# A change to a kernel

A Trainium2 kernel in raw Bass for eight cores. Each change is traced through the code before it is run; then its result is given, and at the end why.

## The reference

~~~python
import math
import jax, jax.numpy as jnp
from jax import lax
import numpy as np
D_MODEL = 4096
BATCH = 4
SEQ = 4096
DEPTH = 1
HEAD_DIM = 128
N_Q_HEADS = 16
N_KV_HEADS = 4
GQA_GROUP = N_Q_HEADS // N_KV_HEADS
ATTN_W = N_Q_HEADS * HEAD_DIM
KV_W = N_KV_HEADS * HEAD_DIM
WINDOW = 128
BLOCK = 128
N_BUCKETS = 32
MAX_DISTANCE = 128
GMLP_HEADS = 16
GMLP_HEAD_DIM = 128
GMLP_W = GMLP_HEADS * GMLP_HEAD_DIM
CHUNK = 128
MIX_W = ATTN_W + GMLP_W
IN_W = ATTN_W + 2 * KV_W + 2 * GMLP_W
D_FF = 4 * D_MODEL
EPS = 1e-6
NEG = -1e30
kernel_name = "hybrid_window_gqa_gmlp_block"
def rmsnorm(x, g):
    xf = x.astype(jnp.float32)
    y = xf * lax.rsqrt(jnp.mean(xf * xf, axis=-1, keepdims=True) + EPS)
    return (y * g.astype(jnp.float32)).astype(x.dtype)
def t5_bucket(rel):
    nb = N_BUCKETS // 2
    max_exact = nb // 2
    ret = (rel > 0).astype(np.int32) * nb
    n = np.abs(rel)
    large = max_exact + (np.log(np.maximum(n, 1).astype(np.float32) / max_exact)
                         / math.log(MAX_DISTANCE / max_exact) * (nb - max_exact)).astype(np.int32)
    large = np.minimum(large, nb - 1)
    return ret + np.where(n < max_exact, n, large)
def band_layout(seq):
    nblk = seq // BLOCK
    a = np.arange(BLOCK)[:, None]
    s = np.arange(3 * BLOCK)[None, :]
    rel = s - BLOCK - a
    blk = np.arange(nblk)[:, None, None]
    k_pos = (blk - 1) * BLOCK + s[None]
    valid = (k_pos >= 0) & (k_pos < seq) & (np.abs(rel)[None] <= WINDOW)
    return rel, valid
def banded(t, nblk):
    B, _, H, D = t.shape
    tp = jnp.pad(t, ((0, 0), (BLOCK, BLOCK), (0, 0), (0, 0)))
    tb = tp.reshape(B, nblk + 2, BLOCK, H, D)
    return jnp.concatenate([tb[:, :-2], tb[:, 1:-1], tb[:, 2:]], axis=2)
def windowed_gqa(q, k, v, q_gain, k_gain, rel_bias, sink):
    B, S, _ = q.shape
    nblk = S // BLOCK
    q = rmsnorm(q.reshape(B, S, N_Q_HEADS, HEAD_DIM), q_gain)
    k = rmsnorm(k.reshape(B, S, N_KV_HEADS, HEAD_DIM), k_gain)
    v = v.reshape(B, S, N_KV_HEADS, HEAD_DIM)
    qb = q.reshape(B, nblk, BLOCK, N_KV_HEADS, GQA_GROUP, HEAD_DIM)
    kb = banded(k, nblk)
    vb = banded(v, nblk)
    rel, valid = band_layout(S)
    bias = rel_bias[jnp.asarray(t5_bucket(rel))]
    bias = jnp.transpose(bias, (2, 0, 1)).reshape(N_KV_HEADS, GQA_GROUP, BLOCK, 3 * BLOCK)
    s = jnp.einsum('bnqkgd,bnskd->bnkgqs', qb, kb).astype(jnp.float32) * (HEAD_DIM ** -0.5)
    s = jnp.where(jnp.asarray(valid)[None, :, None, None], s + bias.astype(jnp.float32), NEG)
    sink_l = sink.astype(jnp.float32).reshape(N_KV_HEADS, GQA_GROUP)[:, :, None, None]
    m = jnp.maximum(jnp.max(s, axis=-1, keepdims=True), sink_l)
    p = jnp.exp(s - m)
    p = p / (jnp.sum(p, axis=-1, keepdims=True) + jnp.exp(sink_l - m))
    o = jnp.einsum('bnkgqs,bnskd->bnqkgd', p.astype(v.dtype), vb)
    return o.reshape(B, S, ATTN_W)
def spatial_gating(u, v, v_gain, w_s, b_s):
    B, S, _ = u.shape
    nchunk = S // CHUNK
    u = jax.nn.gelu(u)
    v = rmsnorm(jax.nn.gelu(v), v_gain)
    vc = v.reshape(B, nchunk, CHUNK, GMLP_HEADS, GMLP_HEAD_DIM)
    sv = jnp.einsum('hts,bcshd->bcthd', w_s, vc) + b_s.T[None, None, :, :, None]
    return u * sv.reshape(B, S, GMLP_W)
def setup_inputs(seed: int = 0) -> dict:
    key = jax.random.key(seed)
    ks = jax.random.split(key, 16)
    f = jnp.float32
    L = DEPTH
    nrm = lambda k, shape, sc: jax.random.normal(k, shape, f) * sc
    return {
        "x": nrm(ks[0], (BATCH, SEQ, D_MODEL), 1.0),
        "norm1": 1.0 + nrm(ks[1], (L, D_MODEL), 0.02),
        "w_in": nrm(ks[2], (L, D_MODEL, IN_W), D_MODEL ** -0.5),
        "q_gain": 1.0 + nrm(ks[3], (L, HEAD_DIM), 0.02),
        "k_gain": 1.0 + nrm(ks[4], (L, HEAD_DIM), 0.02),
        "rel_bias": nrm(ks[5], (N_BUCKETS, N_Q_HEADS), 0.5),
        "attn_sink": nrm(ks[6], (L, N_Q_HEADS), 0.5),
        "attn_out_gain": 1.0 + nrm(ks[7], (L, ATTN_W), 0.02),
        "gmlp_v_gain": 1.0 + nrm(ks[8], (L, GMLP_W), 0.02),
        "gmlp_w_s": nrm(ks[9], (L, GMLP_HEADS, CHUNK, CHUNK), CHUNK ** -0.5),
        "gmlp_b_s": 1.0 + nrm(ks[10], (L, GMLP_HEADS, CHUNK), 0.1),
        "gmlp_out_gain": 1.0 + nrm(ks[11], (L, GMLP_W), 0.02),
        "w_out": nrm(ks[12], (L, MIX_W, D_MODEL), MIX_W ** -0.5),
        "norm2": 1.0 + nrm(ks[13], (L, D_MODEL), 0.02),
        "w1": nrm(ks[14], (L, D_MODEL, D_FF), D_MODEL ** -0.5),
        "w2": nrm(ks[15], (L, D_FF, D_MODEL), D_FF ** -0.5),
    }
def reference(x, norm1, w_in, q_gain, k_gain, rel_bias, attn_sink, attn_out_gain,
              gmlp_v_gain, gmlp_w_s, gmlp_b_s, gmlp_out_gain, w_out, norm2, w1, w2):
    o_k = ATTN_W
    o_v = o_k + KV_W
    o_u = o_v + KV_W
    o_g = o_u + GMLP_W
    for l in range(DEPTH):
        h = rmsnorm(x, norm1[l])
        z = jnp.einsum('bsd,de->bse', h, w_in[l])
        a = windowed_gqa(z[..., :o_k], z[..., o_k:o_v], z[..., o_v:o_u],
                         q_gain[l], k_gain[l], rel_bias, attn_sink[l])
        g = spatial_gating(z[..., o_u:o_g], z[..., o_g:], gmlp_v_gain[l],
                           gmlp_w_s[l], gmlp_b_s[l])
        mix = jnp.concatenate([rmsnorm(a, attn_out_gain[l]), rmsnorm(g, gmlp_out_gain[l])], axis=-1)
        x = x + jnp.einsum('bse,ed->bsd', mix, w_out[l])
        h = rmsnorm(x, norm2[l])
        hid = jnp.square(jax.nn.relu(jnp.einsum('bsd,df->bsf', h, w1[l])))
        x = x + jnp.einsum('bsf,fd->bsd', hid, w2[l])
    return x
~~~

## The kernel

This version passes the check below.

~~~python
import math
import os
from functools import reduce
import numpy as np
import concourse.bass as bass
import concourse.mybir as mybir
from concourse.bass_utils import run_bass_kernel_spmd
F32 = mybir.dt.float32
BF16 = mybir.dt.bfloat16
U8 = mybir.dt.uint8
AF = mybir.ActivationFunctionType
ALU = mybir.AluOpType
AX = mybir.AxisListType
DTSZ = {F32: 4, BF16: 2, U8: 1}
D = 4096
NCORE = 8
TOK_CORE = 2048
NTILE = 4
TB = 4
TT = 512
IN_W = 7168
D_FF = 16384
EPS = 1e-6
O_K, O_V, O_U, O_G = 2048, 2560, 3072, 5120
NSLOT = 5
SLOT_B = 8192
OFF_P = 0
OFF_Q = OFF_P + 32768
OFF_H = OFF_Q + 32768
OFF_R = OFF_H + 8192
OFF_X1 = OFF_R + 16384
OFF_SLOTS = OFF_X1 + 65536
OFF_Z = OFF_SLOTS + NSLOT * SLOT_B
OFF_RS2 = OFF_Z + 8192
OFF_SAVE = OFF_RS2 + 2048
OFF_GT = OFF_SAVE + 4096
OFF_ONES = OFF_GT + 512
OFF_ONEB = OFF_ONES + 512
OFF_SMALL = OFF_ONEB + 256
ARENA = OFF_SMALL + 2 * 256
X_KT = OFF_X1
X_V = X_KT + 6144
X_EX = X_V + 6144
X_PT = X_EX + 8192
X_T = X_PT + 6144
X_E = X_T + 7 * 2048
def _prod(s):
    return reduce(lambda a, b: a * b, s, 1)
class Op:
    __slots__ = ("eng", "fn", "is_dma", "chan", "deps", "signal", "tick", "idx", "dval")
    def __init__(self, eng, fn, is_dma, chan):
        self.eng = eng
        self.fn = fn
        self.is_dma = is_dma
        self.chan = chan
        self.deps = {}
        self.signal = False
        self.tick = 0
        self.dval = 0
class Cell:
    __slots__ = ("w", "dw", "r", "dr")
    def __init__(self):
        self.w = {}
        self.dw = []
        self.r = {}
        self.dr = []
class Sched:
    ENGS = ("pe", "act", "dve", "pool", "sp")
    def __init__(self):
        self.ops = {e: [] for e in self.ENGS}
        self.cells = {}
        self.chan_last = {}
        self.chan_count = {}
        self.nops = 0
    @staticmethod
    def _cells(ap):
        name = ap.tensor.name
        if name == "arena":
            cs = 256
        elif name == "psum":
            cs = 2048
        else:
            return ()
        esz = DTSZ[ap.dtype]
        pstep = tuple(ap.ap)[0][0]
        off = int(ap.offset)
        if pstep > 0:
            off = off % pstep
        lo = off * esz
        hi = lo + esz
        for step, cnt in tuple(ap.ap)[1:]:
            if step >= 0:
                hi += step * (cnt - 1) * esz
            else:
                lo += step * (cnt - 1) * esz
        return [(name, c) for c in range(lo // cs, (hi - 1) // cs + 1)]
    def add(self, eng, fn, reads=(), writes=(), chan=None, after=()):
        is_dma = chan is not None
        op = Op(eng, fn, is_dma, chan)
        deps = op.deps
        def dep(o, raw):
            if o is op:
                return
            if o.is_dma:
                deps[o] = True
                return
            same = (o.eng == eng)
            if same and not is_dma and eng == "pe":
                return
            deps[o] = True
        rcells = []
        for ap in reads:
            rcells.extend(self._cells(ap))
        wcells = []
        for ap in writes:
            wcells.extend(self._cells(ap))
        for key in rcells:
            st = self.cells.get(key)
            if st is None:
                st = self.cells[key] = Cell()
            for o in st.w.values():
                dep(o, True)
            for o in st.dw:
                dep(o, True)
        for key in wcells:
            st = self.cells.get(key)
            if st is None:
                st = self.cells[key] = Cell()
            for o in st.r.values():
                dep(o, False)
            for o in st.dr:
                dep(o, False)
            for o in st.w.values():
                dep(o, False)
            for o in st.dw:
                dep(o, False)
        for o in after:
            dep(o, True)
        if is_dma:
            prev = self.chan_last.get(chan)
            if prev is not None:
                deps[prev] = True
            self.chan_last[chan] = op
            n = self.chan_count.get(chan, 0) + 1
            self.chan_count[chan] = n
            op.dval = 16 * n
        for o in deps:
            if not o.is_dma:
                o.signal = True
        for key in rcells:
            st = self.cells[key]
            if is_dma:
                st.dr.append(op)
            else:
                st.r[eng] = op
        for key in wcells:
            st = self.cells[key]
            if st.r or st.dr:
                st.r = {}
                st.dr = []
                st.dw = []
            if is_dma:
                st.dw.append(op)
            else:
                st.w[eng] = op
        self.ops[eng].append(op)
        self.nops += 1
        return op
    def emit(self, nc, block, sems, chan_sems):
        for e in self.ENGS:
            t = 0
            for op in self.ops[e]:
                if op.signal and not op.is_dma:
                    t += 1
                    op.tick = t
        def run(eng_name, engine):
            waited = {}
            for op in self.ops[eng_name]:
                need = {}
                for o in op.deps:
                    if o.is_dma:
                        s, v = chan_sems[o.chan], o.dval
                    else:
                        s, v = sems[o.eng], o.tick
                    if waited.get(s, 0) >= v:
                        continue
                    if need.get(s, (None, 0))[1] < v:
                        need[s] = (s, v)
                for s, v in need.values():
                    engine.wait_ge(s, v)
                    waited[s] = v
                if op.fn is None:
                    continue
                ins = op.fn(engine)
                if op.is_dma:
                    ins.then_inc(chan_sems[op.chan], 16)
                elif op.signal:
                    ins.then_inc(sems[op.eng], 1)
        block.tensor(lambda e: run("pe", e))
        block.scalar(lambda e: run("act", e))
        block.vector(lambda e: run("dve", e))
        block.gpsimd(lambda e: run("pool", e))
        block.sync(lambda e: run("sp", e))
def build_program():
    nc = bass.Bass("TRN2", target_bir_lowering=False)
    xn_d = nc.dram_tensor("xn", [NTILE, 128, 32, 640], F32, kind="ExternalInput").ap()
    xl_d = nc.dram_tensor("xl", [128, 32, 128], F32, kind="ExternalInput").ap()
    edge_d = nc.dram_tensor("edge", [128, 2], F32, kind="ExternalInput").ap()
    eb_d = nc.dram_tensor("eb", [128, 4, 1536], F32, kind="ExternalInput").ap()
    valid_d = nc.dram_tensor("valid", [128, 384], F32, kind="ExternalInput").ap()
    gt_d = nc.dram_tensor("gt", [128, 128], F32, kind="ExternalInput").ap()
    sink_d = nc.dram_tensor("attn_sink", [1, 16], F32, kind="ExternalInput").ap()
    bs_d = nc.dram_tensor("bs", [1, 2048], F32, kind="ExternalInput").ap()
    ws_d = nc.dram_tensor("gmlp_w_s", [128, 2048], F32, kind="ExternalInput").ap()
    w_in_d = nc.dram_tensor("w_in", [56, 128, 4096], F32, kind="ExternalInput").ap()
    w_out_d = nc.dram_tensor("w_out", [32, 128, 4096], F32, kind="ExternalInput").ap()
    w1_d = nc.dram_tensor("w1", [128, 128, 4096], F32, kind="ExternalInput").ap()
    w2_d = nc.dram_tensor("w2", [128, 128, 4096], F32, kind="ExternalInput").ap()
    y_d = nc.dram_tensor("y", [NTILE, 128, 32, 512], F32, kind="ExternalOutput").ap()
    e_d = nc.dram_tensor("escr", [128, 4, 1536], F32).ap()
    arena = nc.alloc_sbuf_tensor("arena", [128, ARENA], U8)
    psum = nc.alloc_psum_tensor("psum", [128, 4096], F32)
    def V(off, dt, *shape):
        n = _prod(shape) * DTSZ[dt]
        ap = arena[:, off:off + n].bitcast(dt)
        if len(shape) == 2:
            ap = ap.rearrange("p (a b) -> p a b", b=shape[1])
        elif len(shape) == 3:
            ap = ap.rearrange("p (a b c) -> p a b c", b=shape[1], c=shape[2])
        return ap
    PQ = [V(OFF_P, BF16, 32, 512), V(OFF_Q, BF16, 32, 512)]
    HAL = V(OFF_H, BF16, 32, 128)
    hid = [V(OFF_R + i * 8192, BF16, 8, 512) for i in range(2)]
    wsT = V(OFF_R, BF16, 16, 128)
    bbc = V(OFF_R + 4096, F32, 16, 128)
    sinkr = V(OFF_R + 12288, BF16, 4, 512)
    x1 = V(OFF_X1, F32, 32, 512)
    slots = [OFF_SLOTS + i * SLOT_B for i in range(NSLOT)]
    Z = [V(OFF_Z + i * 2048, F32, 512) for i in range(4)]
    rs2 = V(OFF_RS2, F32, 512)
    savK = V(OFF_SAVE, BF16, 4, 256)
    savV = V(OFF_SAVE + 2048, BF16, 2, 512)
    GT = V(OFF_GT, F32, 128)
    g1T = GT[:, 0:32]
    g2T = GT[:, 32:64]
    aogT = GT[:, 64:80]
    gogT = GT[:, 80:96]
    vgT = GT[:, 96:112]
    kg = GT[:, 113:114]
    ones32 = V(OFF_ONES, F32, 128)
    ones16 = V(OFF_ONEB, BF16, 128)
    SM = V(OFF_SMALL, F32, 64)
    SM2 = V(OFF_SMALL + 256, F32, 64)
    edge = SM[:, 0:2]
    epsc = SM[:, 2:3]
    qgs = SM[:, 3:4]
    sinkc = SM[:, 16:32]
    ssv = SM2[:, 0:16]
    rv4 = SM2[:, 16:20]
    sv4 = SM2[:, 20:24]
    kT = V(X_KT, BF16, 4, 768)
    vS = V(X_V, BF16, 6, 512)
    EX = [V(X_EX + i * 2048, F32, 512) for i in range(4)]
    PT = [V(X_PT + i * 3072, BF16, 3, 512) for i in range(2)]
    XT = [V(X_T + i * 2048, F32, 512) for i in range(7)]
    E = V(X_E, F32, 4, 3, 512)
    S = Sched()
    def pbank(b):
        return psum[:, b * 512:(b + 1) * 512]
    bank_ctr = [0]
    def bank():
        b = bank_ctr[0] % 8
        bank_ctr[0] += 1
        return pbank(b)
    aux_ctr = [0]
    def aux():
        b = 4 + aux_ctr[0] % 4
        aux_ctr[0] += 1
        return pbank(b)
    def mm(out, lhsT, rhs, start, stop, skip=False):
        return S.add("pe", lambda e: e.matmul(out, lhsT, rhs, start=start, stop=stop, skip_group_check=skip),
                     reads=[lhsT, rhs], writes=[out])
    def act(out, in_, func, scale=None, bias=None, accum=None):
        kw = {}
        rd = [in_]
        wr = [out]
        if scale is not None:
            kw["scale"] = scale
            if not isinstance(scale, float):
                rd.append(scale)
        if bias is not None:
            kw["bias"] = bias
            if not isinstance(bias, float):
                rd.append(bias)
        if accum is not None:
            kw["accum_out"] = accum
            wr.append(accum)
        return S.add("act", lambda e: e.activation(out, in_, func, **kw), reads=rd, writes=wr)
    def tt(out, in0, in1, op, eng="dve"):
        return S.add(eng, lambda e: e.tensor_tensor(out, in0, in1, op), reads=[in0, in1], writes=[out])
    def ts(out, in0, s1, s2, op0, op1=None, eng="dve"):
        rd = [in0] + [s for s in (s1, s2) if s is not None and not isinstance(s, float)]
        if op1 is None:
            return S.add(eng, lambda e: e.tensor_scalar(out, in0, s1, s2, op0), reads=rd, writes=[out])
        return S.add(eng, lambda e: e.tensor_scalar(out, in0, s1, s2, op0, op1), reads=rd, writes=[out])
    def stt(out, in0, scalar, in1, op0, op1, eng="dve"):
        rd = [in0, in1] + ([] if isinstance(scalar, float) else [scalar])
        return S.add(eng, lambda e: e.scalar_tensor_tensor(out, in0, scalar, in1, op0, op1), reads=rd, writes=[out])
    def red(out, in_, eng="dve"):
        return S.add(eng, lambda e: e.tensor_reduce(out, in_, AX.X, ALU.add), reads=[in_], writes=[out])
    def cp(out, in_, eng="dve"):
        return S.add(eng, lambda e: e.tensor_copy(out, in_), reads=[in_], writes=[out])
    def mset(out, val, eng="dve"):
        return S.add(eng, lambda e: e.memset(out, val), reads=[], writes=[out])
    sp_ctr = [0]
    def dma_sp(out, in_, after=()):
        ch = "sp%d" % (sp_ctr[0] % 8)
        sp_ctr[0] += 1
        return S.add("sp", lambda e: e.dma_start(out=out, in_=in_), reads=[in_], writes=[out], chan=ch, after=after)
    slot_ctr = [0]
    def load_slot(src, kcs, cols):
        i = slot_ctr[0] % NSLOT
        hold = {1: x_ld[2:3], 2: x_ld[5:6], 3: x_ld[7:8]}.get(slot_ctr[0], ())
        slot_ctr[0] += 1
        flat = V(slots[i], BF16, 4096)
        S.add("pool", lambda e: e.dma_start(out=flat, in_=src), reads=[], writes=[flat], chan="w%d" % i, after=hold)
        return V(slots[i], BF16, kcs, cols)
    def bc(ap, n):
        p, a = ap.shape[0], ap.shape[1]
        return ap.unsqueeze(2).to_broadcast([p, a, n])
    def bcm(ap, n):
        p, a = ap.shape[0], ap.shape[1]
        return ap.unsqueeze(1).to_broadcast([p, n, a])
    def v3(ap, b=128):
        return ap.rearrange("p (a b) -> p a b", b=b)
    now = [0]
    later = []
    seq = [0]
    def at(dt, fn):
        seq[0] += 1
        later.append((now[0] + dt, seq[0], fn))
    def tick():
        now[0] += 1
        while True:
            due = [q for q in later if q[0] <= now[0]]
            if not due:
                return
            q = min(due)
            later.remove(q)
            q[2]()
    def flush():
        while later:
            now[0] = min(q[0] for q in later) - 1
            tick()
    def invroot(out, in_, mean):
        act(out, in_, AF.Ln, scale=float(mean), bias=epsc)
        act(out, out, AF.Exp, scale=-0.5)
    mset(ones32, 1.0)
    mset(ones16, 1.0)
    mset(epsc, EPS)
    dma_sp(GT, gt_d)
    x_ld = [dma_sp(x1[:, g * 4:(g + 1) * 4, :], xn_d[0, :, g * 4:(g + 1) * 4, 0:512]) for g in range(8)]
    def norm_own(t, dst, xsrc):
        acc, sq = Z[3], Z[2]
        steps = []
        def chunk(k):
            xc = xsrc(k)
            act(sq, xc, AF.Square)
            if k == 0:
                cp(acc, sq)
            else:
                tt(acc, acc, sq, ALU.add)
            ts(dst[:, k, :], xc, g1T[:, k:k + 1], None, ALU.mult)
        def root():
            b = bank()
            mm(b, ones32, acc, True, True)
            invroot(acc, b, 1.0 / D)
        def scale(k):
            tt(dst[:, k, :], dst[:, k, :], acc, ALU.mult)
        for k in range(32):
            steps.append(lambda k=k: chunk(k))
        steps.append(root)
        for k in range(32):
            steps.append(lambda k=k: scale(k))
        return steps
    def norm_halo(src, dst, bk):
        acc, sq = Z[3], Z[2]
        steps = []
        def fetch(g):
            dma_sp(v3(Z[g % 2]), src[:, g * 4:(g + 1) * 4, :])
        def chunk(g):
            xc = Z[g % 2]
            if g < 7:
                fetch(g + 1)
            act(sq, xc, AF.Square)
            if g == 0:
                cp(acc, sq)
            else:
                tt(acc, acc, sq, ALU.add)
            tt(dst[:, g * 4:(g + 1) * 4, :], v3(xc), bc(g1T[:, g * 4:(g + 1) * 4], 128), ALU.mult)
        def root():
            b = bk()
            for i in range(4):
                mm(b[:, 0:128], ones32, acc[:, i * 128:(i + 1) * 128], i == 0, i == 3)
            invroot(acc[:, 0:128], b[:, 0:128], 1.0 / D)
        def scale(g):
            d = dst[:, g * 8:(g + 1) * 8, :]
            tt(d, d, bcm(acc[:, 0:128], 8), ALU.mult)
        steps.append(lambda: fetch(0))
        for g in range(8):
            steps.append(lambda g=g: chunk(g))
        steps.append(root)
        for g in range(4):
            steps.append(lambda g=g: scale(g))
        return steps
    hL = V(OFF_Q + 16384, BF16, 32, 128)
    for k in range(32):
        act(Z[k % 4], x1[:, k, :], AF.Square)
        mm(pbank(7), ones32, Z[k % 4], k == 0, k == 31)
        ts(PQ[0][:, k, :], x1[:, k, :], g1T[:, k:k + 1], None, ALU.mult)
    invroot(rs2, pbank(7), 1.0 / D)
    for k in range(32):
        tt(PQ[0][:, k, :], PQ[0][:, k, :], rs2, ALU.mult)
    dma_sp(edge, edge_d)
    ts(qgs, GT[:, 112:113], float(128 ** -0.5), None, ALU.mult)
    vmask = V(OFF_SAVE, F32, 384)
    idm = V(OFF_SAVE + 1536, F32, 128)
    S.add("pool", lambda e: e.memset(idm, 0.0), writes=[idm])
    S.add("pool", lambda e: e.affine_select(out=idm, in_=idm, pattern=[[-1, 128]], compare_op=ALU.not_equal,
                                            fill=1.0, base=0, channel_multiplier=1), reads=[idm], writes=[idm])
    sk = V(OFF_SAVE + 2048, F32, 16)
    skh = V(OFF_SAVE + 2304, BF16, 16)
    skf = V(OFF_SAVE + 2560, F32, 16)
    dma_sp(sk, sink_d[0:1, :].to_broadcast([128, 16]))
    dma_sp(vmask, valid_d)
    def sink_rows():
        act(sk, sk, AF.Exp)
        for r in range(3):
            cp(skh, sk)
            cp(skf, skh)
            if r == 0:
                ts(sinkc, skf, idm[:, 0:1], None, ALU.mult)
            else:
                stt(sinkc, skf, idm[:, r:r + 1], sinkc, ALU.mult, ALU.add)
            if r < 2:
                tt(sk, sk, skf, ALU.subtract)
    e_wr = []
    def band_factor(kv):
        eb = E[:, kv]
        dma_sp(eb.rearrange("p a b -> p (a b)"), eb_d[:, kv, :])
        act(eb, eb, AF.Exp)
        for j in range(3):
            tt(v3(eb[:, j, :]), v3(eb[:, j, :]), bcm(vmask[:, j * 128:(j + 1) * 128], 4), ALU.mult)
        e_wr.append(dma_sp(e_d[:, kv, :], eb.rearrange("p a b -> p (a b)")))
    last_stores = []
    for t in range(NTILE):
        hA = PQ[t % 2]
        mix = PQ[(t + 1) % 2]
        h2 = hA
        win = [0]
        def next_in(kcs, cols):
            s = load_slot(w_in_d[win[0]], kcs, cols)
            win[0] += 1
            return s
        rn = [0]
        def head_norm(b, n, outs, gain, tm):
            sq = XT[rn[0] % 3][:, 0:n]
            r = XT[3 + rn[0] % 3][:, 0:n]
            sb = pbank(6 + rn[0] % 2)[:, 0:n]
            rn[0] += 1
            act(sq, b[:, 0:n], AF.Square)
            def fin():
                mm(sb, ones32, sq, True, True)
                invroot(r, sb, 1.0 / 128)
                for o, c0, c1 in outs:
                    stt(o, b[:, c0:c1], gain, r[:, c0:c1], ALU.mult, ALU.mult)
            at(tm, fin)
        cc = [0]
        def pair_banks():
            c = cc[0] % 3
            cc[0] += 1
            return [pbank(2 * c), pbank(2 * c + 1)]
        def save_edge():
            cp(savK, kT[:, :, 512:768])
            cp(savV, vS[:, 4:6, :])
        def keys():
            win[0] = 0
            for c in range(2):
                bks = pair_banks()
                xb = pair_banks() if t == 0 else None
                for kh in range(2):
                    sl = next_in(16, 256)
                    for f in range(2):
                        for dc in range(16):
                            k = kh * 16 + dc
                            w = sl[:, dc, f * 128:(f + 1) * 128]
                            mm(bks[f][:, 0:384], w, hA[:, k, 128:512], k == 0, k == 31)
                            mm(bks[f][:, 384:512], w, HAL[:, k, :], False, k == 31, True)
                            if t == 0:
                                mm(xb[f][:, 0:128], w, hL[:, k, :], k == 0, k == 31)
                                mm(xb[f][:, 128:256], w, hA[:, k, 0:128], False, k == 31, True)
                            if dc % 8 == 7:
                                tick()
                        if kh == 1:
                            kv = c * 2 + f
                            head_norm(bks[f], 512, [(kT[:, kv, 256:768], 0, 512)], kg, 2)
                            if t == 0:
                                head_norm(xb[f], 256, [(kT[:, kv, 0:256], 0, 256)], kg, 2)
            if t > 0:
                cp(kT[:, :, 0:256], savK)
                cp(vS[:, 0:2, :], savV)
        def values():
            win[0] = 4
            if t == 0:
                flush()
                vb = [(0, lambda k: hL[:, k, :]), (1, lambda k: hA[:, k, 0:128])]
            else:
                vb = []
            vb += [(b + 1, (lambda k, b=b: hA[:, k, b * 128:(b + 1) * 128])) for b in (1, 2, 3)]
            vb.append((5, lambda k: HAL[:, k, :]))
            base = (cc[0] % 3) * 2
            cc[0] += 2 if t else 3
            vbk = [pbank((base + i) % 6) for i in range(len(vb))]
            for ks in range(4):
                sl = next_in(8, 512)
                for i, (blk, lf) in enumerate(vb):
                    for dc in range(8):
                        k = ks * 8 + dc
                        mm(vbk[i], lf(k), sl[:, dc, :], k == 0, k == 31)
                    tick()
                    if ks == 3:
                        act(vS[:, blk, :], vbk[i], AF.Copy)
        def queries():
            win[0] = 8
            for c in range(8):
                bks = pair_banks()
                for kh in range(2):
                    sl = next_in(16, 256)
                    for f in range(2):
                        for dc in range(16):
                            k = kh * 16 + dc
                            mm(bks[f], sl[:, dc, f * 128:(f + 1) * 128], hA[:, k, :], k == 0, k == 31)
                            if dc % 8 == 7:
                                tick()
                        if kh == 1:
                            head_norm(bks[f], 512, [(mix[:, c * 2 + f, :], 0, 512)], qgs, 2)
                if c == 0 and t > 0:
                    save_edge()
                if c == 1:
                    S.add("pool", lambda e: e.dma_start(out=wsT.rearrange("p a b -> p (a b)"), in_=ws_d),
                          reads=[], writes=[wsT], chan="ws")
                    dma_sp(bbc.rearrange("p a b -> p (a b)"), bs_d[0:1, :].to_broadcast([128, 2048]))
                    if t == 0:
                        sink_rows()
                    cp(sinkr.rearrange("p a (h q) -> p (a h) q", q=128), bc(sinkc, 128))
                    for kv in range(4 if t > 0 else 0):
                        dma_sp(E[:, kv].rearrange("p a b -> p (a b)"), e_d[:, kv, :], after=e_wr)
        if t == 0:
            def aux67():
                rn[0] += 1
                return pbank(6 + (rn[0] - 1) % 2)
            for i, f in enumerate(norm_halo(xn_d[0, :, :, 512:640], HAL, aux67) + norm_halo(xl_d, hL, aux67)):
                at(1 + 2 * i, f)
            for kv in range(4):
                at(57 + kv, lambda kv=kv: band_factor(kv))
            queries()
            flush()
            keys()
            values()
            save_edge()
        else:
            keys()
            values()
            queries()
        win[0] = 24
        exr = [0]
        accA = Z[2]
        def score(i):
            tb, kv = i // 4, i % 4
            pt = PT[i % 2]
            for j in range(3):
                sb = aux()
                mm(sb, kT[:, kv, (tb + j) * 128:(tb + j + 1) * 128], mix[:, kv * 4:kv * 4 + 4, tb * 128:(tb + 1) * 128], True, True)
                ex = EX[exr[0] % 4]
                exr[0] += 1
                act(ex, sb, AF.Exp)
                tt(pt[:, j, :], ex, E[:, kv, j, :], ALU.mult)
            if tb == 0 and t == 0:
                ts(pt[:, 0, :], pt[:, 0, :], edge[:, 0:1], None, ALU.mult)
            if tb == TB - 1 and t == NTILE - 1:
                ts(pt[:, 2, :], pt[:, 2, :], edge[:, 1:2], None, ALU.mult)
        def attend(i):
            tb, kv = i // 4, i % 4
            pt = PT[i % 2]
            den = aux()
            num = aux()
            mm(den, ones16, sinkr[:, kv, :], True, False)
            for j in range(3):
                mm(den, ones16, pt[:, j, :], False, j == 2)
            for j in range(3):
                mm(num, vS[:, tb + j, kv * 128:(kv + 1) * 128], pt[:, j, :], j == 0, j == 2)
            ra = Z[i % 2]
            act(ra, den, AF.Ln)
            act(ra, ra, AF.Exp, scale=-1.0)
            tt(ra, num, ra, ALU.mult)
            tt(mix[:, kv * 4:kv * 4 + 4, tb * 128:(tb + 1) * 128], v3(ra), bc(aogT[:, kv * 4:kv * 4 + 4], 128), ALU.mult)
            if kv == 0:
                act(accA, ra, AF.Square)
            else:
                act(Z[3], ra, AF.Square)
                tt(accA, accA, Z[3], ALU.add)
            if kv == 3:
                def fin():
                    b = aux()
                    for h in range(4):
                        mm(b[:, 0:128], ones32, accA[:, h * 128:(h + 1) * 128], h == 0, h == 3)
                    r = XT[6][:, 0:128]
                    invroot(r, b[:, 0:128], 1.0 / 2048)
                    m = mix[:, 0:16, tb * 128:(tb + 1) * 128]
                    tt(m, m, bcm(r, 16), ALU.mult)
                at(3, fin)
        for i in range(16):
            at(2 + 7 * i, lambda i=i: score(i))
            at(2 + 7 * i + 4, lambda i=i: attend(i))
        for ci in range(4):
            for ks in range(4):
                sl = next_in(8, 512)
                for b in range(4):
                    for dc in range(8):
                        k = ks * 8 + dc
                        mm(pbank(b), hA[:, k, b * 128:(b + 1) * 128], sl[:, dc, :], k == 0, k == 31)
                    if ks == 3:
                        tm = XT[b % 2]
                        act(tm, pbank(b), AF.Gelu_apprx_tanh)
                        cp(mix[:, 16 + ci * 4:20 + ci * 4, b * 128:(b + 1) * 128], v3(tm))
                        act(XT[2], tm, AF.Square, accum=ssv[:, b * 4 + ci:b * 4 + ci + 1])
                    tick()
        red(sv4, ssv.rearrange("p (a b) -> p a b", b=4))
        invroot(rv4, sv4, 1.0 / 2048)
        for b in range(4):
            m = mix[:, 16:32, b * 128:(b + 1) * 128]
            ts(m, m, rv4[:, b:b + 1], None, ALU.mult)
        accG = rs2
        for c in range(8):
            bks = [pbank((c % 2) * 2), pbank((c % 2) * 2 + 1)]
            for kh in range(2):
                sl = next_in(16, 256)
                for f in range(2):
                    h = c * 2 + f
                    for dc in range(16):
                        k = kh * 16 + dc
                        mm(bks[f], sl[:, dc, f * 128:(f + 1) * 128], hA[:, k, :], k == 0, k == 31)
                        if dc % 8 == 7:
                            tick()
                    if kh == 0:
                        sb = aux()
                        for b in range(4):
                            mm(sb[:, b * 128:(b + 1) * 128], mix[:, 16 + h, b * 128:(b + 1) * 128], wsT[:, h, :], True, True)
                        stt(v3(XT[2 + f]), v3(sb), vgT[:, h:h + 1], bcm(bbc[:, h, :], 4), ALU.mult, ALU.add)
                    else:
                        u = XT[f]
                        act(u, bks[f], AF.Gelu_apprx_tanh)
                        tt(u, u, XT[2 + f], ALU.mult)
                        act(mix[:, 16 + h, :], u, AF.Copy, scale=gogT[:, h:h + 1])
                        if h == 0:
                            act(accG, u, AF.Square)
                        else:
                            act(XT[4], u, AF.Square)
                            tt(accG, accG, XT[4], ALU.add)
        flush()
        for g in range(8):
            dma_sp(x1[:, g * 4:(g + 1) * 4, :], xn_d[t, :, g * 4:(g + 1) * 4, 0:512])
        def gate_root():
            b = bank()
            mm(b, ones32, accG, True, True)
            invroot(Z[3], b, 1.0 / 2048)
            for g in range(4):
                m = mix[:, 16 + g * 4:20 + g * 4, :]
                tt(m, m, bcm(Z[3], 4), ALU.mult)
        at(1, gate_root)
        acc2 = Z[2]
        obk = {}
        order = [(0, 0), (1, 0), (2, 0), (0, 1), (1, 1), (2, 1)] + [(p, kh) for p in range(3, 16) for kh in range(2)]
        for p, kh in order:
            if kh == 0:
                obk[p] = [bank(), bank()]
            sl = load_slot(w_out_d[p * 2 + kh], 16, 256)
            for f in range(2):
                for dc in range(16):
                    k = kh * 16 + dc
                    mm(obk[p][f], sl[:, dc, f * 128:(f + 1) * 128], mix[:, k, :], k == 0, k == 31)
                    if dc % 8 == 7:
                        tick()
                if kh == 1:
                    d = p * 2 + f
                    tt(x1[:, d, :], x1[:, d, :], obk[p][f], ALU.add)
                    act(h2[:, d, :], x1[:, d, :], AF.Copy, scale=g2T[:, d:d + 1])
                    if d == 0:
                        act(acc2, x1[:, d, :], AF.Square)
                    else:
                        act(Z[d % 2], x1[:, d, :], AF.Square)
                        tt(acc2, acc2, Z[d % 2], ALU.add)
        flush()
        def root2():
            b = bank()
            mm(b, ones32, acc2, True, True)
            invroot(rs2, b, 1.0 / D)
        at(3, root2)
        if t + 1 < NTILE:
            xb_ = [Z[0], Z[1]]
            def load_x(k, t=t):
                dma_sp(xb_[k % 2], xn_d[t + 1, :, k, 0:512])
                return xb_[k % 2]
            st = norm_own(t + 1, PQ[(t + 1) % 2], load_x) + norm_halo(xn_d[t + 1, :, :, 512:640], HAL, bank)
            for i, f in enumerate(st):
                at(24 + 8 * i, f)
        def ff1(fg, rr):
            for r in rr:
                bks = [bank(), bank()]
                for kh in range(2):
                    sl = load_slot(w1_d[(fg * 4 + r) * 2 + kh], 16, 256)
                    for f in range(2):
                        for dc in range(16):
                            k = kh * 16 + dc
                            mm(bks[f], sl[:, dc, f * 128:(f + 1) * 128], h2[:, k, :], k == 0, k == 31)
                            if dc % 8 == 7:
                                tick()
                for f in range(2):
                    stt(bks[f], bks[f], 0.0, rs2, ALU.max, ALU.mult)
                    act(hid[fg % 2][:, r * 2 + f, :], bks[f], AF.Square)
        def ff2(fg):
            for oc in range(8):
                sl = load_slot(w2_d[fg * 8 + oc], 8, 512)
                for f in range(4):
                    b = bank()
                    d = oc * 4 + f
                    for fc in range(8):
                        mm(b, sl[:, fc, f * 128:(f + 1) * 128], hid[fg % 2][:, fc, :], fc == 0, fc == 7)
                    tick()
                    tt(x1[:, d, :], x1[:, d, :], b, ALU.add)
                    if fg == 15 and (t == NTILE - 1 and oc == 7):
                        last_stores.append(dma_sp(y_d[t, :, d, :], x1[:, d, :]))
                if fg == 15 and not (t == NTILE - 1 and oc == 7):
                    last_stores.append(dma_sp(y_d[t, :, oc * 4:oc * 4 + 4, :], x1[:, oc * 4:oc * 4 + 4, :]))
        ff1(0, range(4))
        for fg in range(16):
            if fg < 15:
                ff1(fg + 1, [0])
            ff2(fg)
            if fg < 15:
                ff1(fg + 1, [1, 2, 3])
        flush()
    S.add("sp", None, after=last_stores)
    chans = sorted(S.chan_count.keys())
    sem_objs = {}
    import contextlib
    with contextlib.ExitStack() as st:
        for e in ("pe", "act", "dve", "pool"):
            sem_objs[e] = st.enter_context(nc.semaphore("s_" + e))
        chan_sems = {c: st.enter_context(nc.semaphore("c_" + c)) for c in chans}
        block = st.enter_context(nc.Block())
        S.emit(nc, block, sem_objs, chan_sems)
    return nc, S
def _t5_bucket(rel):
    nb = 16
    max_exact = 8
    ret = (rel > 0).astype(np.int32) * nb
    n = np.abs(rel)
    large = max_exact + (np.log(np.maximum(n, 1).astype(np.float32) / max_exact)
                         / math.log(128 / max_exact) * (nb - max_exact)).astype(np.int32)
    large = np.minimum(large, nb - 1)
    return ret + np.where(n < max_exact, n, large)
def _host_consts(inputs):
    key = np.arange(128)[:, None, None]
    j = np.arange(3)[None, :, None]
    q = np.arange(128)[None, None, :]
    rel = key + 128 * (j - 1) - q
    ok = np.abs(rel) <= 128
    bk = _t5_bucket(np.where(ok, rel, 0))
    rb = np.asarray(inputs["rel_bias"], np.float32)
    eb = np.ascontiguousarray(rb[bk].transpose(0, 1, 3, 2).reshape(128, 3, 4, 4, 128).transpose(0, 2, 1, 3, 4)).reshape(128, 4, 1536)
    valid = np.ascontiguousarray(ok.astype(np.float32).reshape(128, 384))
    gt = np.zeros((128, 128), np.float32)
    gt[:, 0:32] = np.asarray(inputs["norm1"], np.float32)[0].reshape(32, 128).T
    gt[:, 32:64] = np.asarray(inputs["norm2"], np.float32)[0].reshape(32, 128).T
    gt[:, 64:80] = np.asarray(inputs["attn_out_gain"], np.float32)[0].reshape(16, 128).T
    gt[:, 80:96] = np.asarray(inputs["gmlp_out_gain"], np.float32)[0].reshape(16, 128).T
    gt[:, 96:112] = np.asarray(inputs["gmlp_v_gain"], np.float32)[0].reshape(16, 128).T
    gt[:, 112] = np.asarray(inputs["q_gain"], np.float32)[0]
    gt[:, 113] = np.asarray(inputs["k_gain"], np.float32)[0]
    return eb, valid, gt
def _panels(w, kp, n):
    k_, n_ = w.shape
    a = np.asarray(w, np.float32).reshape(k_ // (128 * kp), kp, 128, n_ // n, n)
    return np.ascontiguousarray(a.transpose(3, 0, 2, 1, 4)).reshape(n_ // n * (k_ // (128 * kp)), 128, kp * n)
_CACHE = {}
def make_in_maps(inputs, cores=range(NCORE)):
    x = np.asarray(inputs["x"], dtype=np.float32)
    eb, valid, gt = _host_consts(inputs)
    w_in = np.asarray(inputs["w_in"], np.float32)[0]
    w2 = np.asarray(inputs["w2"], np.float32)[0]
    shared = {
        "eb": eb, "valid": valid, "gt": gt,
        "w_in": np.concatenate([_panels(w_in[:, 2048:2560], 16, 256), _panels(w_in[:, 2560:3072], 8, 512),
                                _panels(w_in[:, 0:2048], 16, 256), _panels(w_in[:, 5120:7168], 8, 512),
                                _panels(w_in[:, 3072:5120], 16, 256)], axis=0),
        "attn_sink": np.ascontiguousarray(inputs["attn_sink"][0:1]),
        "bs": np.ascontiguousarray(inputs["gmlp_b_s"][0]).reshape(1, 2048),
        "gmlp_w_s": np.ascontiguousarray(np.asarray(inputs["gmlp_w_s"], np.float32)[0].transpose(2, 0, 1)).reshape(128, 2048),
        "w_out": _panels(np.asarray(inputs["w_out"], np.float32)[0], 16, 256),
        "w1": _panels(np.asarray(inputs["w1"], np.float32)[0], 16, 256),
        "w2": np.ascontiguousarray(_panels(w2, 8, 512).reshape(8, 16, 128, 4096).transpose(1, 0, 2, 3)).reshape(128, 128, 4096),
    }
    shared = {k: np.asarray(v, dtype=np.float32) for k, v in shared.items()}
    maps = []
    for c in cores:
        b, half = c // 2, c % 2
        xpad = np.zeros((TOK_CORE + 256, D), np.float32)
        xpad[128:128 + TOK_CORE] = x[b, half * TOK_CORE:(half + 1) * TOK_CORE]
        ed = np.zeros((128, 2), np.float32)
        if half == 1:
            xpad[0:128] = x[b, TOK_CORE - 128:TOK_CORE]
            ed[:, 0] = 1.0
        else:
            xpad[128 + TOK_CORE:] = x[b, TOK_CORE:TOK_CORE + 128]
            ed[:, 1] = 1.0
        xt = np.ascontiguousarray(xpad.T).reshape(32, 128, TOK_CORE + 256).transpose(1, 0, 2)
        m = dict(shared)
        m["xn"] = np.stack([np.ascontiguousarray(xt[:, :, 128 + i * TT:128 + i * TT + 640]) for i in range(NTILE)])
        m["xl"] = np.ascontiguousarray(xt[:, :, 0:128])
        m["edge"] = ed
        maps.append(m)
    return maps
def kernel(**inputs):
    if "nc" not in _CACHE:
        _CACHE["nc"] = build_program()[0]
    nc = _CACHE["nc"]
    maps = make_in_maps(inputs)
    res = run_bass_kernel_spmd(nc, maps, core_ids=list(range(NCORE)))
    out = np.empty((4, 4096, D), np.float32)
    for c in range(NCORE):
        b, half = c // 2, c % 2
        yt = np.asarray(res.results[c]["y"]).reshape(NTILE, 128, 32, TT)
        out[b, half * TOK_CORE:(half + 1) * TOK_CORE] = yt.transpose(0, 3, 2, 1).reshape(TOK_CORE, D)
    return out
~~~

## The check

Each version is built for the chip and then run in the instruction-level simulator with its race detector on. The run must end, and the outputs must be finite and agree with the reference within bounds. A version can fail by a data race, a semaphore race, a deadlock, NaN or inf, wrong values, a read of memory that it has not written, or a refusal by the build. The simulator fills memory that was never written with NaN and refuses most reads of bytes that still belong to an earlier tile.

## Change 1, to the kernel above

~~~diff
--- before.py
+++ after.py
@@ -233,7 +233,6 @@
     hid = [V(OFF_R + i * 8192, BF16, 8, 512) for i in range(2)]
     wsT = V(OFF_R, BF16, 16, 128)
     bbc = V(OFF_R + 4096, F32, 16, 128)
-    sinkr = V(OFF_R + 12288, BF16, 4, 512)
     x1 = V(OFF_X1, F32, 32, 512)
     slots = [OFF_SLOTS + i * SLOT_B for i in range(NSLOT)]
     Z = [V(OFF_Z + i * 2048, F32, 512) for i in range(4)]
@@ -424,26 +423,8 @@
     dma_sp(edge, edge_d)
     ts(qgs, GT[:, 112:113], float(128 ** -0.5), None, ALU.mult)
     vmask = V(OFF_SAVE, F32, 384)
-    idm = V(OFF_SAVE + 1536, F32, 128)
-    S.add("pool", lambda e: e.memset(idm, 0.0), writes=[idm])
-    S.add("pool", lambda e: e.affine_select(out=idm, in_=idm, pattern=[[-1, 128]], compare_op=ALU.not_equal,
-                                            fill=1.0, base=0, channel_multiplier=1), reads=[idm], writes=[idm])
-    sk = V(OFF_SAVE + 2048, F32, 16)
-    skh = V(OFF_SAVE + 2304, BF16, 16)
-    skf = V(OFF_SAVE + 2560, F32, 16)
-    dma_sp(sk, sink_d[0:1, :].to_broadcast([128, 16]))
+    dma_sp(sinkc, sink_d[0:1, :].to_broadcast([128, 16]))
     dma_sp(vmask, valid_d)
-    def sink_rows():
-        act(sk, sk, AF.Exp)
-        for r in range(3):
-            cp(skh, sk)
-            cp(skf, skh)
-            if r == 0:
-                ts(sinkc, skf, idm[:, 0:1], None, ALU.mult)
-            else:
-                stt(sinkc, skf, idm[:, r:r + 1], sinkc, ALU.mult, ALU.add)
-            if r < 2:
-                tt(sk, sk, skf, ALU.subtract)
     e_wr = []
     def band_factor(kv):
         eb = E[:, kv]
@@ -468,9 +449,14 @@
             r = XT[3 + rn[0] % 3][:, 0:n]
             sb = pbank(6 + rn[0] % 2)[:, 0:n]
             rn[0] += 1
+            hi = V(X_T + 6 * 2048, BF16, 512)[:, 0:n]
+            lo = V(X_T + 6 * 2048 + 1024, BF16, 512)[:, 0:n]
             act(sq, b[:, 0:n], AF.Square)
+            act(hi, b[:, 0:n], AF.Square)
+            tt(lo, sq, hi, ALU.subtract)
             def fin():
-                mm(sb, ones32, sq, True, True)
+                mm(sb, ones16, hi, True, False)
+                mm(sb, ones16, lo, False, True)
                 invroot(r, sb, 1.0 / 128)
                 for o, c0, c1 in outs:
                     stt(o, b[:, c0:c1], gain, r[:, c0:c1], ALU.mult, ALU.mult)
@@ -503,9 +489,9 @@
                                 tick()
                         if kh == 1:
                             kv = c * 2 + f
-                            head_norm(bks[f], 512, [(kT[:, kv, 256:768], 0, 512)], kg, 2)
+                            head_norm(bks[f], 512, [(kT[:, kv, 256:768], 0, 512)], kg, 1)
                             if t == 0:
-                                head_norm(xb[f], 256, [(kT[:, kv, 0:256], 0, 256)], kg, 2)
+                                head_norm(xb[f], 256, [(kT[:, kv, 0:256], 0, 256)], kg, 1)
             if t > 0:
                 cp(kT[:, :, 0:256], savK)
                 cp(vS[:, 0:2, :], savV)
@@ -551,8 +537,7 @@
                           reads=[], writes=[wsT], chan="ws")
                     dma_sp(bbc.rearrange("p a b -> p (a b)"), bs_d[0:1, :].to_broadcast([128, 2048]))
                     if t == 0:
-                        sink_rows()
-                    cp(sinkr.rearrange("p a (h q) -> p (a h) q", q=128), bc(sinkc, 128))
+                        act(sinkc, sinkc, AF.Exp)
                     for kv in range(4 if t > 0 else 0):
                         dma_sp(E[:, kv].rearrange("p a b -> p (a b)"), e_d[:, kv, :], after=e_wr)
         if t == 0:
@@ -594,13 +579,13 @@
             pt = PT[i % 2]
             den = aux()
             num = aux()
-            mm(den, ones16, sinkr[:, kv, :], True, False)
             for j in range(3):
-                mm(den, ones16, pt[:, j, :], False, j == 2)
+                mm(den, ones16, pt[:, j, :], j == 0, j == 2)
             for j in range(3):
                 mm(num, vS[:, tb + j, kv * 128:(kv + 1) * 128], pt[:, j, :], j == 0, j == 2)
             ra = Z[i % 2]
-            act(ra, den, AF.Ln)
+            for h in range(4):
+                act(ra[:, h * 128:(h + 1) * 128], den[:, h * 128:(h + 1) * 128], AF.Ln, bias=sinkc[:, kv * 4 + h:kv * 4 + h + 1])
             act(ra, ra, AF.Exp, scale=-1.0)
             tt(ra, num, ra, ALU.mult)
             tt(mix[:, kv * 4:kv * 4 + 4, tb * 128:(tb + 1) * 128], v3(ra), bc(aogT[:, kv * 4:kv * 4 + 4], 128), ALU.mult)
@@ -616,8 +601,11 @@
                         mm(b[:, 0:128], ones32, accA[:, h * 128:(h + 1) * 128], h == 0, h == 3)
                     r = XT[6][:, 0:128]
                     invroot(r, b[:, 0:128], 1.0 / 2048)
-                    m = mix[:, 0:16, tb * 128:(tb + 1) * 128]
-                    tt(m, m, bcm(r, 16), ALU.mult)
+                    def part(g):
+                        m = mix[:, g * 4:g * 4 + 4, tb * 128:(tb + 1) * 128]
+                        tt(m, m, bcm(r, 4), ALU.mult)
+                    for g in range(4):
+                        at(2 + g, lambda g=g: part(g))
                 at(3, fin)
         for i in range(16):
             at(2 + 7 * i, lambda i=i: score(i))
@@ -652,12 +640,12 @@
                         mm(bks[f], sl[:, dc, f * 128:(f + 1) * 128], hA[:, k, :], k == 0, k == 31)
                         if dc % 8 == 7:
                             tick()
-                    if kh == 0:
+                    if kh == (c == 0):
                         sb = aux()
                         for b in range(4):
                             mm(sb[:, b * 128:(b + 1) * 128], mix[:, 16 + h, b * 128:(b + 1) * 128], wsT[:, h, :], True, True)
                         stt(v3(XT[2 + f]), v3(sb), vgT[:, h:h + 1], bcm(bbc[:, h, :], 4), ALU.mult, ALU.add)
-                    else:
+                    if kh == 1:
                         u = XT[f]
                         act(u, bks[f], AF.Gelu_apprx_tanh)
                         tt(u, u, XT[2 + f], ALU.mult)
@@ -677,7 +665,7 @@
             for g in range(4):
                 m = mix[:, 16 + g * 4:20 + g * 4, :]
                 tt(m, m, bcm(Z[3], 4), ALU.mult)
-        at(1, gate_root)
+        at(6, gate_root)
         acc2 = Z[2]
         obk = {}
         order = [(0, 0), (1, 0), (2, 0), (0, 1), (1, 1), (2, 1)] + [(p, kh) for p in range(3, 16) for kh in range(2)]
~~~

### Trace

1. The hunks in order.
 - `sinkr` (OFF_R + 12288) goes.
 - `idm`, `sk`, `skh`, `skf` and `sink_rows` go. `sinkc` (SM[:, 16:32]) is loaded by DMA directly.
 - `head_norm` gains `hi` and `lo`, each BF16 of 1024 bytes, both inside XT[6]. The ones32 matmul becomes two ones16 matmuls into bank 6 or 7.
 - Keys pass `tm` 1 instead of 2.
 - `act(sinkc, sinkc, AF.Exp)` replaces the sink rows.
 - `attend` drops the sink matmul and does four Ln activations with a `sinkc` bias.
 - The attention scaling becomes four delayed `part(g)` steps reading XT[6].
 - The spatial matmul for c == 0 moves to kh == 1.
 - `gate_root` moves from tick 1 to tick 6.

2. Removed names: does anything still use `sinkr`, `idm`, `sk` or `sink_rows`? The call and the matmul are edited out and the copy to `sinkr` is deleted. `vmask` remains at OFF_SAVE, 1536 bytes. No dangling name is left.

3. `sinkc` by DMA. The cell at OFF_SMALL also holds `edge`, `epsc` and `qgs`, so the add() walk orders the DMA after the `epsc` memset and after the ACT reads of `epsc`. The Exp at c == 1 of t == 0 reads `sinkc` and depends on the DMA through `st.dw`. It runs once, since it stands under `if t == 0`. Later Ln activations name `bias=sinkc[...]`, which `act` adds to `rd`, so a read-after-write dependency exists on the same engine too. Closed.

4. `head_norm` in queries. Are `hi` and `lo`, single buffers, still intact when `fin` reads them? For c=0, kh=1, f=0, the writes occur at tick T and `fin` is due at T+2. The f=1 loop ticks at dc=7 and dc=15, so T+2 falls before the head_norm of f=1. That one's `fin` is due two ticks later, inside the next c's kh=0, and the next writes come six ticks on. Intact here, and for the middle and last c as well.

5. `head_norm` in keys at t > 0: `tm` is 1, one call per f, two ticks apart. `fin` fires at dc=7 of the next f. Intact.

6. `head_norm` in keys at t == 0. At kh=1, f=0 the code runs
 `head_norm(bks[f], 512, [(kT[:, kv, 256:768], 0, 512)], kg, 1)` and then directly
 `head_norm(xb[f], 256, [(kT[:, kv, 0:256], 0, 256)], kg, 1)`.
 No tick() stands between them. Is the first `fin` run before the second writes? `at(tm, fin)` only appends to `later`, and only tick() or flush() calls it. So the add order is:
 - call A: sq_A (XT[rn%3]) = squares of 512 columns; hi = the same in bf16; lo = sq_A − hi;
 - call B: sq_B in another XT; hi[:, 0:256] = squares of xb; lo[:, 0:256] = sq_B − hi;
 - tick at f=1, dc=7: fin A sums `hi` and `lo` over 512 columns, then fin B over 256.
 The old code rotated `sq` over three buffers, so A's squares survived. `hi` and `lo` come from the fixed address `X_T + 6 * 2048`, without rotation.

7. What fin A then computes: in columns 0:256 its bank holds the sums of squares of xb, not of bks. Columns 256:512 are right. `stt(o, b, gain, r, ...)` scales bks columns 0:256 by the inverse roots of other tokens. bks[:, 0:384] comes from hA[:, k, 128:512], so the wrong keys are tokens 128 to 383 of tile 0, kT[:, kv, 256:512], for every kv (c=0,1 and f=0,1).

8. Is this a race? The scheduler records the second `act(hi, ...)` as a write after the DVE read of `hi`, and fin's matmuls as reads after it. Every access waits on a semaphore, so the order is fixed and wrong.

9. Finite? For core half 0, xl is zero, because `xpad[0:128]` stays zero. Then xb[:, 0:128] is zero, and fin A's r in columns 0:128 is exp(-0.5 ln(EPS)) = 1000. Keys of tokens 128 to 255 are then scaled by about 1000 rather than near 1. Scores reach hundreds to thousands, since qgs already holds 128^-0.5 and scores are otherwise near unit size. `act(ex, sb, AF.Exp)` without a maximum subtracted overflows fp32 above about 88. So `ex` becomes +inf, and the product with a zero factor in E (the masked corners from `vmask`) is NaN; elsewhere inf goes into `pt`.

10. This corrects the expectation of finite scaling in step 7: it holds for half 1 cores, where xl holds real tokens, and the ratio is off by several percent. On half 0 cores (c even) it is not finite. Block 128:255 is kT[:, kv, 256:384], which is key block index 2, read by score for tb=0, 1 and 2 with tb + j = 2. kT is BF16, and 1000 is representable. `den` becomes inf, Ln of it is inf or NaN, and num is inf or NaN, so `tt(ra, num, ra)` gives NaN.

11. The Ln bias form: den[:, h*128..] plus exp(sink) of head kv*4+h; pt's columns run h then q, as `v3(...)` on mix does. Correct and legal: ScalarE reads PSUM, and bias is a [128,1] operand.

12. `part(g)`: r in XT[6] is read at fin + 2 to fin + 5. The next fin is 28 ticks later. The last attend is at tick 111, fin at 114, parts by 119, against 128 ticks; `flush()` precedes the x1 reload in any case. Head norms of the next tile come later. Closed.

13. Spatial move: for c=0, `kh == True` holds at kh=1, so XT[2+f] is written just before `tt(u, u, XT[2 + f], ...)`. For c=1 to 7 it is at kh=0 as before. Closed.

14. `gate_root` at tick 6: the first three order entries are kh=0 and use k 0 to 15, 12 ticks. mix[:, 16:32] is first read after tick 12. Its bank() falls between obk[1] and obk[2], so it is distinct from all open groups. Closed.

15. Weighing. The shared `hi`/`lo` pair at t == 0 keys is overwritten on every schedule. Race detection stays quiet, and the build accepts each operand. For cores whose left halo is zero, the key scale becomes 1000 and Exp overflows during tile 0, ahead of any output comparison. A core with a real halo would give only finite wrong values. The forecast is inf or NaN on the way, with plain wrong values as the second possibility.

Verdict before the run: it produces NaN or inf (chance of passing: 3 in 100).

### Result

The version produced NaN or inf.

~~~text
NonfiniteError: dt.float32@psum_set+3072:[[4096, 128], [1, 512]]_acted has 30658 nonfinite elements, 46.7803955078125%
~~~

## Trying a fix

Steps 6 to 10 found it. `psum_set+3072` is bank 6, the third `aux()` bank, where score(0) puts j = 2, the key block scaled by about 1000; 46.78% nonfinite fits `Exp` overflowing on nearly every positive score. `hi` and `lo` must rotate per call.

~~~diff
--- before.py
+++ after.py
@@ -450,6 +450,7 @@
             sb = pbank(6 + rn[0] % 2)[:, 0:n]
             rn[0] += 1
-            hi = V(X_T + 6 * 2048, BF16, 512)[:, 0:n]
-            lo = V(X_T + 6 * 2048 + 1024, BF16, 512)[:, 0:n]
+            hl = X_T + (3 + (rn[0] - 1) % 3) * 2048
+            hi = V(hl, BF16, 512)[:, 0:n]
+            lo = V(hl + 1024, BF16, 512)[:, 0:n]
             act(sq, b[:, 0:n], AF.Square)
             act(hi, b[:, 0:n], AF.Square)
~~~

`hi` and `lo` now fill the call's own `r` buffer, which rotates over three, and at most two calls are pending. `fin` writes `r` only after both matmuls have read the pair, and the 256-byte cells record that write after read. No space is added, and the index counts back the increment already made. The remaining risk is a second fault hidden behind the early stop, such as in the delayed `part` steps; none was found. Chance of passing: 92 in 100.

The patched version passed the check.

The run confirms that the overwritten pair was the fault and that no other fault shows; the patched version was not run on a chip. The patch cures it: each call keeps its own `hi` and `lo`, and nothing of the change is taken back. Writes of `hi` and `lo` now wait for the last uses of that buffer by the call three rotation steps earlier, in place of the previous call's reads of the shared pair. No hunk was tested alone.

## Why change 1 failed

Values held for a queued `fin` must outlive every call made before that `fin` runs. The rule comes from the code: `at` only queues, and only `tick()` or `flush()` runs what is due. Before the change, `sq` was the SBUF scratch that `fin` read, and it rotated over three buffers. The semaphores enforce the wrong order, so a chip would scale the same keys by the same wrong factors (not run).

The trace in hindsight. Step 6 decided it, and steps 7 and 9 carried it to the right cause. Step 5 is too broad: its two ticks are the gap from f=0 to f=1, while f=1 to the next c's f=0 is six, and the last `fin` of `keys()` runs at the first tick of `values()`, not at dc=7 of a next f. Its conclusion stands, since `fin` is due after one tick. Step 10 says that it corrects an expectation of finite scaling in step 7, but step 7 states none. The message settles the open choice in step 15 between nonfinite and merely wrong values. Steps 4, 12 and 14 recount correctly. The patched version keeps the hunks of steps 11 to 14 unaltered and passes, which supports their closings in the simulator.

To carry over. When a change adds scratch that a deferred closure reads later, count how many calls can write it before a tick or a flush runs the closure, including paths taken only on the first tile, and compare with the number of buffers.
